# A change to a kernel

A Trainium2 kernel in Tile. Each change is traced through the code before it is run; then its result is given, and at the end why.

## The inputs

From the reference program:

~~~python
D_MODEL = 1024
BATCH = 1
SEQ = 512
DEPTH = 1
D_MIX = 2 * D_MODEL
D_ML = D_MIX // 2
N_ML_HEADS = 4
ML_HEAD_DIM = D_ML // N_ML_HEADS
QK_CONV = 4
ML_CHUNK = 128
D_CV = D_MIX - D_ML
CV_KERNEL = 31
N_IN = 2 * D_ML + D_ML + D_ML + 2 * N_ML_HEADS + 2 * D_CV
D_FF = ((8 * D_MODEL // 3 + 127) // 128) * 128
FFN_KERNEL = 3
N_MOD = 6
EPS = 1e-6
DEPTH_2 = 2
CHUNK = 64
Q_BLOCK = 128
N_MIXERS = 2
FOX_HEADS = 16
FOX_HEAD_DIM = D_MODEL // FOX_HEADS
HGRN_EXPAND = 128
HGRN_HEADS = D_MODEL // HGRN_EXPAND
HGRN_HEAD_DIM = HGRN_EXPAND
D_FF_2 = -(-8 * D_MODEL // (3 * 256)) * 256
N_FOX = (DEPTH_2 + 1) // 2
N_HGRN = DEPTH_2 // 2
_drawn_inputs = setup_inputs
def setup_inputs(seed=0):
    out = dict(first_inputs(seed))
    for name, value in second_inputs(seed + 1).items():
        if name != "x":
            out[name + "_2"] = value
    return out
def setup_inputs(seed=0):
    import zlib
    import numpy as np
    out = dict(_drawn_inputs(seed))
    spreads = {}
    factors = {'qk_conv_b': 8.0,
     'igate_b': 200.0,
     'cv_ln_b': 4.023,
     'ffn_conv_b': 3.252,
     'hgrn_gnorm_2': 133.042}
    for name, (base, spread) in spreads.items():
        noise = np.random.default_rng([zlib.crc32(name.encode()), seed]).standard_normal(out[name].shape)
        drawn = base * np.exp(spread * noise) if base else spread * noise
        out[name] = __import__('jax').numpy.asarray(drawn.astype(out[name].dtype))
    for name, factor in factors.items():
        out[name] = (out[name] * factor).astype(out[name].dtype)
    return out
~~~

## The kernel

This version passes the check below. Parts that the changes do not touch are left out, as marked.

~~~python
from contextlib import contextmanager
import numpy as np
import concourse.bass as bass
import concourse.tile as tile
from concourse import mybir
from concourse.masks import make_identity
F32 = mybir.dt.float32
F32R = mybir.dt.float32r
U8 = mybir.dt.uint8
AF = mybir.ActivationFunctionType
ALU = mybir.AluOpType
PSUM = bass.MemoryType.PSUM
T = 512
HALVES = (slice(0, 256), slice(256, 512))
D = 1024
KB = 8
# ... lines 17 to 22 left out
_PCOLS = [
    ("c", 8), ("ada_b", 48), ("mix_pre_g", 8), ("mix_post_g", 8), ("ffn_pre_g", 8),
# ... lines 25 to 28 left out
PCOL = {}
# ... lines 30 to 38 left out
def units(w, starts):
    kb = w.shape[0] // 128
    u = np.stack([w[:, s:s + 128].reshape(kb, 128, 128).transpose(1, 0, 2) for s in starts])
    return np.ascontiguousarray(u).reshape(len(starts), 128, kb * 128)
def units_tok(w, start):
    u = []
    for g in range(4):
        blk = w[:, start + g * 256:start + (g + 1) * 256].reshape(2, 4, 128, 256)
        u.append(blk.transpose(0, 2, 1, 3).reshape(2, 128, 1024))
# ... lines 48 to 50 left out
def layout(inp):
    g = {k: np.asarray(v) for k, v in inp.items()}
    out = {}
    out["xT"] = np.ascontiguousarray(g["x"][0].reshape(T, KB, 128).transpose(2, 1, 0)).reshape(128, KB * T)
# ... lines 55 to 59 left out
    put("ada_b", cols(g["ada_b"]))
    for n in ("mix_pre_g", "mix_post_g", "ffn_pre_g", "ffn_post_g", "ml_norm_g", "cv_dw_b", "cv_ln_g",
# ... lines 62 to 71 left out
    a = g["ada_w"][0].reshape(KB, 128, 6, 8, 128)
    out["ada0"] = np.ascontiguousarray(a[:, :, 0:2].transpose(3, 1, 0, 2, 4)).reshape(8, 128, 2048)
    out["ada1"] = np.ascontiguousarray(a[:, :, 2:].reshape(KB, 128, 8, 512).transpose(2, 1, 0, 3)).reshape(8, 128, 4096)
    w = g["w_in"][0]
    out["wgate"] = np.ascontiguousarray(w[:, 4096:4104].reshape(KB, 128, 8).transpose(1, 0, 2)).reshape(128, 64)
# ... lines 77 to 84 left out
    def ffn(tag, up, down, first, second):
        out["up" + tag] = units(up, [s for j in range(FFB) for s in (first + 128 * j, second + 128 * j)])
        for i, (c0, n) in enumerate(CHUNKS):
            out["dn%s%d" % (tag, i)] = units(down[c0 * 128:(c0 + n) * 128], seq(0, 8))
    ffn("a", g["ffn_up"][0], g["ffn_down"][0], FFB * 128, 0)
    for i, tag in enumerate("bc"):
        ffn(tag, g["ffn_w_in_2"][i], g["ffn_w_out_2"][i], 0, FFB * 128)
    w = g["fox_w_in_2"][0]
    out["wff"] = np.ascontiguousarray(w[:, 3072:].reshape(KB, 128, FOXH).transpose(1, 0, 2)).reshape(128, 8 * FOXH)
# ... lines 94 to 101 left out
    return out
class Weights:
    def __init__(self, k, names):
        self.k = k
        self.src = [(n, u) for n, order in names for u in order]
        self.raw = []
        self.done = self.taken = 0
        self.ready = []
    def load(self, upto):
        k = self.k
        while len(self.raw) < min(upto, len(self.src)):
            n, u = self.src[len(self.raw)]
            ap = k.A[n]
            t = k.wp.tile([128, 1024], F32, name="w", tag="w", bufs=k.bufs["w"])[:, 0:ap.shape[2]]
            k.nc.sync.dma_start(t, ap[u])
            self.raw.append(t)
    def split(self, upto):
        k, nc = self.k, self.k.nc
        while self.done < min(upto, len(self.src)):
            self.load(self.done + 1)
            raw = self.raw[self.done]
            size = raw.shape[1]
            wh = k.wp.tile([128, 1024], F32R, name="wh", tag="wh", bufs=k.bufs["wh"])[:, 0:size]
            nc.scalar.copy(wh, raw)
            wl = k.wp.tile([128, 1024], F32R, name="wl", tag="wl", bufs=k.bufs["wl"])[:, 0:size]
# ... lines 127 to 132 stand in the diff
            self.load(self.taken + 1 + self.k.load_ahead)
        self.taken += 1
# ... lines 135 to 140 stand in the diff
        self.ss = k.blk("ss")
    def square(self, m, hf):
        k = self.k
        c = slice(0, T) if hf is None else HALVES[hf]
        if m == KB - 1:
            self.last[hf] = k.tmp(shape=[128, 256])
            k.nc.scalar.activation(self.last[hf], self.y[m][:, c], AF.Square)
        else:
            k.square_acc(self.ss[:, c], self.y[m][:, c], m == 0)
    def r(self, hf):
        return self.k.rms(self.ss[:, HALVES[hf]], D, [self.last[hf]])
class Norm:
    def __init__(self, k, g, gn, name=None):
        self.k, self.g, self.gn, self.name = k, g, gn, name
        self.U, self.rb, self.n, self.done = [], {}, [0, 0], set()
        self.ss, self.last, self.box = None, {}, {"r": {}}
    def chain(self, out, hf):
        k = self.k
        yield
        r = out.r(hf)
        yield
        self.out = out
        self.rb[hf] = k.bcast(r)
        while self.n[hf] < KB:
            yield
            self.upto(self.n[hf] + 1, hf)
    def upto(self, n, hf):
        while self.n[hf] < min(n, KB):
            self.block(self.n[hf], hf)
            self.n[hf] += 1
            if self.n[hf] == KB:
                self.k.sides.append(self.pre(hf))
    def block(self, j, hf):
        k, nc, c = self.k, self.k.nc, HALVES[hf]
        x, s = k.X[j][:, c], self.gn[:, j:j + 1]
        k.residual(x, self.out.y[j][:, c], self.rb[hf], self.g[:, j:j + 1])
        if len(self.U) <= j:
            self.U.append((k.blk("U", F32R), k.blk("U", F32R)))
        hi, lo = self.U[j][0][:, c], self.U[j][1][:, c]
        nc.scalar.activation(hi, x, AF.Copy, scale=s)
        k.V.scalar_tensor_tensor(lo, x, s, hi.bitcast(F32), op0=ALU.mult, op1=ALU.subtract)
        if self.ss is None:
            self.ss = k.blk("ss")
        if j == KB - 1:
            self.last[hf] = k.tmp(shape=[128, 256])
            nc.scalar.activation(self.last[hf], x, AF.Square)
        else:
            k.square_acc(self.ss[:, c], x, j == 0)
    def pre(self, hf):
        k, c = self.k, HALVES[hf]
        yield
        r = self.box["r"][hf] = k.rms(self.ss[:, c], D, [self.last[hf]])
        yield
        if "rb" not in self.box:
            self.box["rb"] = k.blk("rb")
        k.nc.scalar.copy(self.box["rb"][:, c], k.bcast(r))
        self.done.add(hf)
    def get(self, kb, hf):
        k = self.k
        while hf not in self.rb:
            k.slot()
        self.upto(kb + 2, hf)
        return self.U[kb]
    def finish(self):
        while len(self.done) < 2:
            self.k.slot()
        if self.name:
            self.k.dump(self.name, self.k.X)
class ModNorm:
    box = None
    def __init__(self, k, g, gain, shift):
        self.k, self.g, self.gain, self.shift = k, g, gain, shift
        self.U, self.rb, self.n, self.ss = [], {}, [0, 0], None
    def chain(self, out, hf):
# ... lines 215 to 218 left out
        rb = k.bcast(r)
        if self.ss is None:
            self.ss = k.blk("ss")
        for j in range(KB):
            x = k.X[j][:, c]
            k.residual(x, out.y[j][:, c], rb, self.g[:, j:j + 1])
            if j == KB - 1:
                last = k.tmp(shape=[128, 256])
                k.nc.scalar.activation(last, x, AF.Square)
            else:
                k.square_acc(self.ss[:, c], x, j == 0)
# ... lines 230 to 232 left out
        r = k.rms(self.ss[:, c], D, [last])
        yield
        rb = k.tmp(shape=[128, 256])
        k.nc.scalar.copy(rb, k.bcast(r))
        self.rb[hf] = rb
    def get(self, kb, hf):
        k, c = self.k, HALVES[hf]
        while hf not in self.rb:
            k.slot()
        while self.n[hf] < min(kb + 2, KB):
            j = self.n[hf]
            t = k.tmp(shape=[128, 256])
            k.V.tensor_mul(t, k.X[j][:, c], self.rb[hf])
            k.V.tensor_scalar(t, t, self.gain[:, j:j + 1], self.shift[:, j:j + 1], op0=ALU.mult, op1=ALU.add)
            if len(self.U) <= j:
                self.U.append((k.blk("U", F32R), k.blk("U", F32R)))
            hi, lo = self.U[j][0][:, c], self.U[j][1][:, c]
            k.nc.scalar.copy(hi, t)
            k.V.tensor_sub(lo, t, hi.bitcast(F32))
            self.n[hf] += 1
        return self.U[kb]
    def finish(self):
        self.k.dump("x1", self.k.X)
class Final:
    def __init__(self, k, g):
        self.k, self.g = k, g
    def chain(self, out, hf):
# ... lines 260 to 263 left out
        rb = k.bcast(r)
        o = k.out.rearrange("p (k t) -> p k t", k=KB)
        for j in range(KB):
            x = k.X[j][:, c]
            k.residual(x, out.y[j][:, c], rb, self.g[:, j:j + 1])
            k.nc.sync.dma_start(o[:, j, c], x)
class Kernel:
    def __init__(self, tc, A, out, dump=None, stop=None):
        self.tc, self.nc, self.A, self.out = tc, tc.nc, A, out
        self.dump_fn, self.stop = dump, stop
        self.V, self.PE = self.nc.vector, self.nc.tensor
        self.load_ahead = 5
        self.posts, self.sides = [], []
        self.waiting = []
        self.maxside, self.rate, self.credit = 2, 1.0, 0.0
    def dump(self, name, tiles):
        if self.dump_fn:
            self.dump_fn(self, name, tiles)
    def blk(self, tag, dt=F32, shape=None):
        return self.bp.tile(shape or [128, T], dt, name=tag, tag=tag, bufs=self.bufs[tag])
    def tmp(self, dt=F32, shape=None):
        return self.blk("t", dt, shape)
    def mm(self, shape=None):
        return self.pp.tile(shape or [128, T], F32, name="mm", tag="mm", bufs=4)
    def ax(self, shape=None):
        return self.pp.tile(shape or [128, T], F32, name="ax", tag="ax", bufs=4)
    def small(self, shape, dt=F32, tag="sm", bufs=6):
        return self.sp.tile(shape, dt, name=tag, tag=tag, bufs=bufs)
    def const(self, shape, name, dt=F32):
        return self.cp.tile(shape, dt, name=name, tag=name)
    def p(self, name, i=0, n=1):
        o, _ = PCOL[name]
        return self.par[:, o + i:o + i + n]
    def post(self, fn, lag=1):
        self.posts.append([lag, fn])
    def slot(self):
        for e in self.posts:
            e[0] -= 1
        while self.posts and self.posts[0][0] < 0:
            self.posts.pop(0)[1]()
        while self.waiting and len(self.sides) < self.maxside:
            self.sides.append(self.waiting.pop(0))
        self.credit += self.rate
        while self.credit >= 1.0:
            self.credit -= 1.0
            for g in list(self.sides):
                if next(g, self) is self:
                    self.sides.remove(g)
            while self.waiting and len(self.sides) < self.maxside:
                self.sides.append(self.waiting.pop(0))
    def fill(self, gen, late=1000000):
        p = self.tc.cur_priority
        self.tc.cur_priority = p + late
        for _ in gen:
            pass
        self.tc.cur_priority = p
    def side(self, gen):
        self.waiting.append(gen)
    def flush_posts(self):
        while self.posts:
            self.posts.pop(0)[1]()
    def drain(self):
        while self.sides or self.waiting:
            self.credit = 0.0
            self.slot()
        self.flush_posts()
    def mm3(self, ps, lhs, rhs, start, stop):
        (lh, ll), (rh, rl) = lhs, rhs
        mm = self.PE.matmul
        mm(ps, lh, rh, start=start, stop=False)
        mm(ps, lh, rl, start=False, stop=False)
        mm(ps, ll, rh, start=False, stop=stop)
    def unit(self, U, evac, lag=1):
        wh, wl = self.W.take()
        ps = self.mm()
        kb = wh.shape[1]
        for k in range(kb):
            self.mm3(ps, (wh[:, k], wl[:, k]), U[k], k == 0, k == kb - 1)
            if k in (2, 5) or k == kb - 1:
                if k == kb - 1:
                    self.post(lambda: evac(ps), lag)
                self.slot()
    def unit_tok(self, U, evac, lag=1):
        ws = [self.W.take(256), self.W.take(256)]
        mm = self.PE.matmul
        for tb in range(4):
            ts = slice(tb * 128, (tb + 1) * 128)
            ps = self.mm([128, 256])
            for k in range(KB):
                wh, wl = ws[k // 4]
                lh, ll = U[k][0][:, ts], U[k][1][:, ts]
                mm(ps, lh, wh[:, k % 4], start=k == 0, stop=False)
                mm(ps, lh, wl[:, k % 4], start=False, stop=False)
                mm(ps, ll, wh[:, k % 4], start=False, stop=k == 7)
                if k in (3, 7):
# ... lines 359 to 371 stand in the diff
                for ps, ev in zip(pss, evacs):
                    self.post(lambda ps=ps, ev=ev: ev(ps), 0)
            self.slot()
    def group_halves(self, norm, evacs, extra=None):
        n = len(evacs)
        ws = [self.W.take(ahead=n if i == 0 else 0, load=i == 0) for i in range(n)]
        pss = [self.mm() for _ in range(n)]
        for hf, c in enumerate(HALVES):
            if hf == 0:
                key = lambda q: (q[0] + 2 * (q[1] == n - 1), q[1])
            else:
                key = lambda q: q if q[0] < 5 else (5 + q[1], q[0])
            seen = -1
            for e, (k, i) in enumerate(sorted(((k, i) for k in range(KB) for i in range(n)), key=key)):
                U = norm.get(k, hf)
                if k > seen:
                    seen = k
                    if extra:
                        extra(k, (U[0][:, c], U[1][:, c]), c)
                self.mm3(pss[i][:, c], (ws[i][0][:, k], ws[i][1][:, k]), (U[0][:, c], U[1][:, c]), k == 0, k == KB - 1)
                if e % n == n - 1:
                    self.slot()
        norm.finish()
        for ps, ev in zip(pss, evacs):
            self.post(lambda ps=ps, ev=ev: ev(ps), 0)
        self.slot()
    def tail(self, F, out, evac, nxt, done=4):
        kb, n = len(F), KB - done
        ws = [self.W.take(ahead=n - 1 if i == 0 else 0, load=i == 0) for i in range(n)]
        pss = [self.mm() for _ in range(n)]
        for hf, c in enumerate(HALVES):
            for i, ((wh, wl), ps) in enumerate(zip(ws, pss)):
                for k in range(kb):
                    self.mm3(ps[:, c], (wh[:, k], wl[:, k]), (F[k][0][:, c], F[k][1][:, c]), k == 0, k == kb - 1)
                    if k == kb - 1:
                        self.post(lambda ps=ps, i=i, hf=hf: evac(done + i, ps, hf), 0 if i == n - 1 else 1)
                    if k in (kb // 2 - 1, kb - 1):
                        self.slot()
            self.sides.append(nxt.chain(out, hf))
    def col_sums(self, ps, ss, more=()):
        src, n = [ss, *more], ps.shape[1]
        for i, a in enumerate(src):
            for tb in range(n):
                self.PE.matmul(ps[:, tb], a[:, tb * 128:(tb + 1) * 128], self.ones[:, 0:ps.shape[2]],
                               start=i == 0 and tb == 0, stop=i == len(src) - 1 and tb == n - 1)
    def rpow(self, v):
        r = self.small([128, v.shape[1]], tag="r")
        self.nc.gpsimd.tensor_tensor(r, v, self.neghalf[:, 0:v.shape[1]], op=ALU.pow)
        return r
    def bcast(self, r):
        n = r.shape[1]
        ps = self.ax([128, n * 128])
        for tb in range(n):
            self.PE.transpose(ps[:, tb * 128:(tb + 1) * 128], r[:, tb:tb + 1].to_broadcast([128, 128]), self.ident)
        return ps
    def rms(self, ss, n, more=()):
        tbs = ss.shape[1] // 128
        ps = self.ax([128, tbs, 128])
        self.col_sums(ps, ss, more)
        v = self.small([128, tbs], tag="v")
        self.V.tensor_scalar(v, ps[:, :, 0], 1.0 / n, EPS, op0=ALU.mult, op1=ALU.add)
        return self.rpow(v)
    def square_acc(self, ss, src, first):
        nc = self.nc
        if first:
            nc.scalar.activation(ss, src, AF.Square)
        else:
            sq = self.tmp(shape=list(src.shape))
            nc.scalar.activation(sq, src, AF.Square)
            self.V.tensor_add(ss, ss, sq)
    def hilo(self, src, tag, tag2=None):
        nc = self.nc
        hi, lo = self.blk(tag, F32R), self.blk(tag2 or tag, F32R)
        nc.scalar.copy(hi, src)
        self.V.tensor_sub(lo, src, hi.bitcast(F32))
        return hi, lo
    def setup(self):
# ... lines 449 to 455 left out
        self.ones = self.const([128, 128], "ones")
        self.V.memset(self.ones, 1.0)
        self.neghalf = self.const([128, 16], "neghalf")
        self.V.memset(self.neghalf, -0.5)
    def load_x(self):
        X = []
        src = self.A["xT"].rearrange("p (k t) -> p k t", k=KB)
        for k in range(KB):
            t = self.blk("X")
            self.nc.sync.dma_start(t, src[:, k])
            X.append(t)
        return X
    def rows_hilo(self, src, tag):
        n = src.shape[0]
        hi, lo = self.blk(tag, F32R, [n, T]), self.blk(tag, F32R, [n, T])
        self.nc.scalar.copy(hi, src)
        self.V.tensor_sub(lo, src, hi.bitcast(F32))
        return hi, lo
    def row_bcast(self, rows, h):
        hi, lo = rows
        n = hi.shape[0]
        ps = self.ax()
        sel = self.identr[0:n, h:h + 1].to_broadcast([n, 128])
        self.PE.matmul(ps, sel, hi, start=True, stop=False)
        self.PE.matmul(ps, sel, lo, start=False, stop=True)
        return ps
    def ada_load(self, j):
        raw = [self.blk("H") for _ in range(4)]
# ... lines 484 to 503 stand in the diff
            t = self.blk(tag)
            self.nc.sync.dma_start(t, self.A["ada1"][i][:, k * 512:(k + 1) * 512])
            raws.append(t)
        acc = self.blk(tag2)
        def work():
            for k in range(KB):
                src = raws[k]
                if k == 0:
                    self.V.tensor_scalar(acc, src, self.cs[:, 0:1], None, op0=ALU.mult)
                else:
                    self.V.scalar_tensor_tensor(acc, src, self.cs[:, k:k + 1], acc, op0=ALU.mult, op1=ALU.add)
                yield
        def fin():
            ps = self.ax([128, 4, 128])
            self.col_sums(ps, acc)
# ... lines 519 to 532 stand in the diff
        nc.scalar.activation(th, half_c, AF.Tanh)
        self.cs = self.const([128, 8], "cs")
        self.V.scalar_tensor_tensor(self.cs, th, 1.0, half_c, op0=ALU.add, op1=ALU.mult)
# ... lines 536 to 572 stand in the diff
        def ev_gt(j):
            def f(ps):
                th_[j] = self.tmp()
                nc.scalar.activation(th_[j], ps, AF.Tanh, scale=0.5)
            return f
        def conv(j):
            y = self.blk("Y")
            nc.scalar.activation(y, G[j], AF.Identity, scale=cvw[:, 240 + j:241 + j], bias=self.p("cv_dw_b", j))
            yield
            for s in range(1, CVK):
                w = (30 - s) * 8 + j
                self.V.scalar_tensor_tensor(y[:, s:], G[j][:, :T - s], cvw[:, w:w + 1], y[:, s:],
                                            op0=ALU.mult, op1=ALU.add)
                yield
            Y.append(y)
            if j == 1:
                ysum.append(self.blk("ss"))
                self.V.tensor_add(ysum[0], Y[0], Y[1])
            elif j > 1:
                self.V.tensor_add(ysum[0], ysum[0], y)
        ysum = []
        mod = self.const([128, 32], "mod")
        fins = []
        def ev_a(j):
            def f(ps):
                g = self.blk("G")
                self.V.scalar_tensor_tensor(g, th_.pop(j), 1.0, ps, op0=ALU.add, op1=ALU.mult)
# ... lines 600 to 608 stand in the diff
                fins.append(self.ada_part(mod, j // 2 - 2, "H", "H"))
        V = [[self.blk("X") for _ in range(2)] for _ in range(4)]
        H = [None] * 8
        qk, tho = {}, {}
        def ev_qk(h, i):
            def f(ps):
                blk = (i // 2) * 8 + h * 2 + i % 2
                w = lambda j: self.p("qk_conv_w", j * 16 + blk)
                t = self.tmp()
                nc.scalar.activation(t, ps, AF.Identity, scale=w(3), bias=self.p("qk_conv_b", blk))
                for s in range(1, 4):
                    self.V.scalar_tensor_tensor(t[:, s:], ps[:, :T - s], w(3 - s), t[:, s:], op0=ALU.mult, op1=ALU.add)
                q = self.blk("Q")
                nc.scalar.activation(q, t, AF.Silu)
                qk[h, i] = q
            return f
        def ev_o(i):
            def f(ps):
                tho[i] = self.blk("Q")
                nc.scalar.activation(tho[i], ps, AF.Tanh, scale=0.5)
            return f
        def ev_v(h):
            def f(tb, ps):
                nc.scalar.copy(V[tb][h // 2][:, (h % 2) * 256:(h % 2) * 256 + 256], ps)
            return f
        for h in range(NH):
            for i in range(4):
                self.unit(U, ev_qk(h, i))
                if h == 1 and i % 2 == 1:
                    fins.pop(0)()
            self.unit_tok(U, ev_v(h))
            self.side(self.ml_head(h, qk, V, tho, H))
# ... lines 641 to 643 left out
        X = self.X = self.load_x()
        def ev_h(n):
            def f(ps):
                mix.y[n] = self.blk("Q")
                nc.scalar.copy(mix.y[n], ps)
            return f
        def getH(k):
            while H[k] is None:
                self.slot()
            return H[k]
        yhl = []
        self.side(self.y_chain(Y, ysum[0], yhl))
        fins.append(self.ada_part(mod, 2, "U", "U"))
        self.group(4, getH, [ev_h(n) for n in range(4)])
        Hs = [getH(k) for k in range(KB)]
        for n in range(4, 8):
            self.unit(Hs, ev_h(n))
            if n == 4:
                fins.append(self.ada_part(mod, 3, "U", "U"))
        g1, sh2, sc2, g2 = [mod[:, i * 8:(i + 1) * 8] for i in range(4)]
# ... lines 664 to 671 left out
        def getY(k):
            while len(yhl) <= k:
                self.slot()
            return yhl[k]
        fins.pop(0)()
        fins.append(self.ada_part(mod, 4, "U", "U"))
        self.group(4, getY, [lambda ps, n=n: ev_y(n, ps, None) for n in range(4)])
        fins.pop(0)()
        fins.append(self.ada_part(mod, 5, "U", "U"))
        def modulation():
# ... lines 682 to 688 left out
            self.V.scalar_tensor_tensor(gp2, sc2, 1.0, self.p("ffn_pre_g", 0, 8), op0=ALU.add, op1=ALU.mult)
        self.sides.append(modulation())
        self.tail(yhl, mix, ev_y, nxt)
        def ada_g2(j):
            if j in (2, 4):
                fins.append(self.ada_part(mod, 5 + j // 2, "G", "Q"))
            if j in (10, 12):
                fins.pop(0)()
# ... lines 697 to 703 left out
    def gate_chain(self, ps):
        nc = self.nc
        g8 = self.blk("Q", shape=[8, T])
        self.V.tensor_scalar(g8, ps, self.p("gate_b")[0:8], None, op0=ALU.add)
        F = self.blk("Q", shape=[8, T])
# ... lines 709 to 715 left out
        psA = self.ax([4, T])
        self.PE.matmul(psA, selI, g8, start=True, stop=False)
        self.PE.matmul(psA, selF, F, start=False, stop=True)
        psF = self.ax([4, T])
        self.PE.matmul(psF, self.ident[0:8, 4:8], F, start=True, stop=True)
        yield
        Ar = self.blk("Q", shape=[4, T])
        self.V.tensor_copy(Ar, psA)
        M = self.blk("Q", shape=[4, T])
        self.V.tensor_tensor_scan(M, Ar, Ar, 0.0, op0=ALU.max, op1=ALU.max)
        mt = self.blk("Q", shape=[4, T])
# ... lines 727 to 729 left out
        self.negM = self.rows_hilo(negM, "rb")
        yield
        yield
        pc = self.ax([128, 2, 4, 4])
        for tb in range(4):
            ts = slice(tb * 128, (tb + 1) * 128)
            self.PE.matmul(pc[:, 0, tb], Ar[:, ts], self.ident[0:4, 0:4], start=True, stop=True)
            self.PE.matmul(pc[:, 1, tb], mt[:, ts], self.ident[0:4, 0:4], start=True, stop=True)
# ... lines 738 to 741 left out
        nc.scalar.activation(self.em2, pc[:, 1], AF.Exp, scale=-2.0)
        self.dump("gates", [Ar, mt])
    def ml_head(self, h, qk, V, tho, H):
# ... lines 745 to 787 left out
        for e in range(2):
# ... lines 789 to 794 left out
            if e:
                yield
                sq = self.tmp()
# ... lines 798 to 809 left out
        self.V.tensor_scalar(d2, d2, EPS, None, op0=ALU.mult)
# ... lines 811 to 814 left out
        rb = self.bcast(r)
# ... lines 816 to 831 left out
    def y_chain(self, Y, ys, out):
        nc = self.nc
        for _ in range(2):
            yield
        mu = self.ax()
        self.PE.matmul(mu, self.ones, ys, start=True, stop=True)
        vs = self.blk("ss")
        for j in range(8):
# ... lines 840 to 843 left out
            else:
                sq = self.tmp()
# ... lines 846 to 849 left out
        rb = self.blk("rb")
# ... lines 851 to 863 left out
        nc.scalar.activation(a, a, AF.Exp, scale=-1.0)
        nc.scalar.activation(a, a, AF.Ln, bias=1.0)
        yield
        b = self.tmp(shape=[n, T])
        self.V.scalar_tensor_tensor(b, x, 0.0, a, op0=ALU.min, op1=ALU.subtract)
# ... lines 869 to 876 left out
        self.V.scalar_tensor_tensor(x, t, g, x, op0=ALU.mult, op1=ALU.add)
    def ffn(self, norm, nxt, beside=lambda j: None):
# ... lines 879 to 881 left out
        acc = out.y
# ... lines 883 to 890 left out
                    self.V.tensor_mul(t, ps, box["rb"])
                nc.scalar.activation(s, t, AF.Silu)
                if box is not None:
                    self.V.tensor_mul(s, s, box["rb"])
# ... lines 895 to 902 left out
        def ev_d(ci, m, ps, hf=None):
# ... lines 904 to 911 left out
        for ci, (c0, n) in enumerate(CHUNKS):
            F = []
# ... lines 914 to 925 left out
            ev = lambda m: lambda ps, ci=ci: ev_d(ci, m, ps)
# ... lines 927 to 936 left out
        nc.scalar.activation(t, ps, AF.Identity, scale=w(2), bias=self.p("ffn_conv_b", b))
# ... lines 938 to 942 left out
    def proj_out(self, O, nxt):
        out = Out(self)
        def ev(m, ps, hf=None):
            c = slice(0, T) if hf is None else HALVES[hf]
            if out.y[m] is None:
                out.y[m] = self.blk("Y")
            self.nc.scalar.copy(out.y[m][:, c], ps[:, c])
            out.square(m, hf)
        def get(k):
            while O[k] is None:
                self.slot()
            return O[k]
        self.group(4, get, [lambda ps, m=m: ev(m, ps) for m in range(4)])
        self.drain()
        self.tail(O, out, ev, nxt)
    def fox(self, norm, nxt):
        nc = self.nc
        U, box = norm.U, norm.box
        wfh, wfl = self.wf
        V = [[self.blk("G") for _ in range(2)] for _ in range(4)]
        qs, ks, O = {}, {}, [None] * 8
        fl = self.ax([FOXH, T])
        def extra(k, u, c):
            self.mm3(fl[:, c], (wfh[:, k], wfl[:, k]), u, k == 0, k == 7)
# ... lines 967 to 969 left out
                self.V.scalar_tensor_tensor(q, ps, -0.125, box["rb"], op0=ALU.mult, op1=ALU.mult)
# ... lines 971 to 975 left out
                self.V.tensor_mul(k, ps, box["rb"])
                ks[p] = k
            return f
        def ev_v(g):
            def f(tb, ps):
                nc.scalar.activation(V[tb][g // 2][:, (g % 2) * 256:(g % 2) * 256 + 256], ps, AF.Copy,
                                     scale=box["r"][tb // 2][:, tb % 2:tb % 2 + 1])
            return f
        self.group_halves(norm, [ev_q(0), ev_k(0), ev_q(1), ev_k(1)], extra=extra)
# ... lines 985 to 996 left out
        self.V.tensor_mul(fl, ps, box["rb"][0:FOXH])
# ... lines 998 to 1003 left out
    def fox_pair(self, p, qs, ks, V, O):
        nc = self.nc
        mm = self.PE.matmul
# ... lines 1007 to 1144 left out
    def hgrn(self, norm, nxt):
        nc = self.nc
        U, box = norm.U, norm.box
        Fs, qs, gs, O = {}, {}, {}, [None] * 8
        V = [[None] * 2 for _ in range(4)]
        def ev_f(h):
            def f(ps):
                t = self.tmp()
                self.V.tensor_mul(t, ps, box["rb"])
                nc.scalar.activation(t, t, AF.Sigmoid)
                f = self.blk("G")
                self.V.tensor_scalar(f, t, self.oml[:, h:h + 1], self.lb[:, h:h + 1], op0=ALU.mult, op1=ALU.add)
                Fs[h] = f
            return f
        def ev_q(h):
            def f(ps):
                q = self.blk("Q")
                self.V.tensor_mul(q, ps, box["rb"])
                qs[h] = q
            return f
        def ev_g(h):
            def f(ps):
                g = self.blk("Q")
                self.V.tensor_mul(g, ps, box["rb"])
# ... lines 1169 to 1171 left out
        def ev_v(g):
            def f(tb, ps):
                if V[tb][g // 2] is None:
                    V[tb][g // 2] = self.blk("Y")
                nc.scalar.activation(V[tb][g // 2][:, (g % 2) * 256:(g % 2) * 256 + 256], ps, AF.Copy,
                                     scale=box["r"][tb // 2][:, tb % 2:tb % 2 + 1])
            return f
        self.group_halves(norm, [ev_f(h) for h in range(4)])
# ... lines 1180 to 1189 left out
    def hgrn_head(self, h, Fs, qs, gs, V, O):
# ... lines 1191 to 1193 left out
        kk, bl = Fs[h], self.blk("Q")
        nc.scalar.activation(bl, kk, AF.Ln)
        self.V.tensor_scalar(kk, kk, -1.0, 1.0, op0=ALU.mult, op1=ALU.add)
        yield
        for tb in range(4):
            ts = slice(tb * 128, (tb + 1) * 128)
            self.V.tensor_tensor_scan(bl[:, ts], self.ones, bl[:, ts], 0.0, op0=ALU.mult, op1=ALU.add)
# ... lines 1201 to 1203 left out
        mm = self.PE.matmul
        pd = self.ax()
        for i in range(4):
            ts = slice(i * 128, (i + 1) * 128)
            mm(pd[:, ts], kk[:, ts], q[:, ts], start=True, stop=True)
        Pd = self.tmp()
        i4 = lambda a: a.rearrange("p (i n) -> p i n", n=128)
        def factors(B):
            v = lambda a: a.rearrange("p (n two b) -> p n two b", two=2, b=B)
            nn = T // (2 * B)
            bm = v(bl)[:, :, 0, B - 1:B].to_broadcast([128, nn, B])
            W = self.tmp()
            self.V.tensor_sub(v(W)[:, :, 0], bm, v(bl)[:, :, 0])
            self.V.tensor_sub(v(W)[:, :, 1], v(bl)[:, :, 1], bm)
            nc.scalar.activation(W, W, AF.Exp)
            return W
        def mult(B, W):
            v = lambda a: a.rearrange("p (n two b) -> p n two b", two=2, b=B)
            self.V.tensor_mul(v(W)[:, :, 0], v(W)[:, :, 0], v(kk)[:, :, 0])
            self.V.tensor_mul(v(W)[:, :, 1], v(W)[:, :, 1], v(q)[:, :, 1])
        def prod(W):
            ps = self.ax()
            for i in range(4):
                ts = slice(i * 128, (i + 1) * 128)
                mm(ps[:, ts], W[:, ts], W[:, ts], start=True, stop=True)
            return ps
        def put(li, B, ps):
            half = lambda a: a.rearrange("p (i n two b) -> p i n two b", i=4, two=2, b=B)[:, :, :, 1]
            self.V.copy_predicated(half(Pd), self.lmask[:, li].rearrange("p (n b) -> p n b", b=B)[:, None]
                                           .to_broadcast([128, 4, 64 // B, B]), half(ps))
        Bs = (64, 32, 16, 8, 4, 2, 1)
        W = factors(Bs[0])
        yield
        self.V.tensor_tensor(i4(Pd), i4(pd), self.ident[:, None, :].to_broadcast([128, 4, 128]), op=ALU.mult)
        ps = None
        for li, B in enumerate(Bs):
            mult(B, W)
# ... lines 1241 to 1244 left out
            ps = prod(W)
            W = Wn
# ... lines 1247 to 1250 left out
        for i in range(3):
            nc.scalar.activation(tile_(EL, i), tile_(bl, i), AF.Exp, scale=-1.0, bias=tot(i))
        nc.scalar.activation(ER[:, 0:384], bl[:, 128:], AF.Exp)
        et = self.small([128, 2], tag="et")
# ... lines 1255 to 1263 left out
        po1 = self.ax([128, 2, 128])
        mm(po1[:, 0], tile_(EL, 0), tile_(ER, 0), start=True, stop=True)
        mm(po1[:, 1], tile_(EL, 2), tile_(ER, 2), start=True, stop=True)
        po2 = self.ax([128, 2, 256])
        for i, l in enumerate((3, 1)):
            for j, r in enumerate((1, 3)):
                mm(po2[:, i, j * 128:(j + 1) * 128], tile_(EL, l), tile_(ER, r), start=True, stop=True)
# ... lines 1271 to 1275 left out
        yield
        while V[3][h // 4] is None or h not in gs:
            yield
        po = self.ax()
        vs = lambda s: V[s][h // 4][:, (h % 4) * 128:(h % 4 + 1) * 128]
        for i in range(4):
            mm(tile_(po, i), vs(i), tile_(Pd, i), start=i == 0, stop=False)
        mm(tile_(po, 1), vs(0), P1[:, 0], start=False, stop=False)
        mm(tile_(po, 3), vs(2), P1[:, 1], start=False, stop=False)
        mm(po[:, 256:], vs(0), P2[:, 0], start=False, stop=False)
        mm(po[:, 256:], vs(1), P2[:, 1], start=False, stop=True)
        yield
        sq = self.tmp()
        nc.scalar.activation(sq, po, AF.Square)
        yield
        r = self.rms(sq, 128)
        yield
        rbo = self.bcast(r)
        yield
        rbs = self.tmp()
        nc.scalar.copy(rbs, rbo)
        o = self.tmp()
        self.V.scalar_tensor_tensor(o, po, self.p("gnorm"), rbs, op0=ALU.mult, op1=ALU.mult)
        self.V.tensor_mul(o, o, gs[h])
        self.dump("hgo%d" % h, [o])
# ... lines 1301 to 1307 stand in the diff
        for h in range(NH):
            names += some("wqk", 4 * h, 4 * h + 4) + some("wv", 2 * h, 2 * h + 2) + some("wo", 2 * h, 2 * h + 2)
        names += every("woh") + every("woy")
        def ffn(tag):
            out = []
            for i, (c0, n) in enumerate(CHUNKS):
                out += some("up" + tag, 2 * c0, 2 * (c0 + n)) + every("dn%s%d" % (tag, i))
            return out
        names += ffn("a") + some("wfqk", 0, 4)
        for p in range(8):
            if p % 2 == 0:
                names += some("wfv", p, p + 2)
            if p >= 2:
                names += some("wfqk", 2 * p, 2 * p + 2)
        names += every("wfo") + ffn("b") + every("whf")
        for h in range(8):
            names += some("whqg", 2 * h, 2 * h + 2)
            if h % 2 == 0:
                names += some("whv", h, h + 2)
        names += every("who") + ffn("c")
        with tc.tile_pool(name="cp", bufs=1) as self.cp, tc.tile_pool(name="sp", bufs=8) as self.sp, \
                tc.tile_pool(name="bp", bufs=1) as self.bp, tc.tile_pool(name="wp", bufs=1) as self.wp, \
                tc.tile_pool(name="pp", bufs=1, space=PSUM) as self.pp, tc.manual_schedule(engines={mybir.EngineType.PE, mybir.EngineType.SP}):
            self.W = Weights(self, names)
            self.setup()
            norm, beside = self.first()
            nxt = Norm(self, self.gm2, self.gains(0, 0), "x2")
            self.ffn(norm, nxt, beside)
            if self.stop == 1:
                return
            norm, nxt = nxt, Norm(self, self.gains(0, 1), self.gains(0, 2), "xmid0")
            self.fox(norm, nxt)
            if self.stop == 2:
                return
            norm, nxt = nxt, Norm(self, self.gains(0, 3), self.gains(1, 0), "xend0")
            self.ffn(norm, nxt)
            if self.stop == 3:
                return
            norm, nxt = nxt, Norm(self, self.gains(1, 1), self.gains(1, 2), "xmid1")
            self.hgrn(norm, nxt)
            if self.stop == 4:
                return
            norm, nxt = nxt, Final(self, self.gains(1, 3))
            self.ffn(norm, nxt)
            self.drain()
def kernel(**inputs):
# ... lines 1354 to 1357 left out
    A = {n: nc.dram_tensor("in_" + n, a.shape, F32, kind="ExternalInput").ap() for n, a in arrays.items()}
    out = nc.dram_tensor("out_0_dram", (128, KB * T), F32, kind="ExternalOutput").ap()
    with tile.TileContext(nc) as tc:
        Kernel(tc, A, out).run()
    r = run_bass_kernel_spmd(nc, [{"in_" + n: a for n, a in arrays.items()}], core_ids=[0])
    y = np.asarray(r.results[0]["out_0_dram"]).reshape(128, KB, T)
    return np.ascontiguousarray(y.transpose(2, 1, 0)).reshape(1, T, D)
~~~

## The check

Each version is built for the chip and then run in the instruction-level simulator with its race detector on. The run must end, and the outputs must be finite and agree with the reference within bounds. A version can fail by a data race, a semaphore race, a deadlock, NaN or inf, wrong values, a read of memory that it has not written, or a refusal by the build. The simulator fills memory that was never written with NaN and refuses most reads of bytes that still belong to an earlier tile. Tile gives a tile its slot at its first write; tiles of one tag take their slots in the order in which the code first writes them, while other ready work may be reordered; a deadlock over slots is found when the kernel is built.

## Change 1, to the kernel above

~~~diff
--- before.py
+++ after.py
@@ -127,6 +127,17 @@
             k.V.tensor_sub(wl, raw, wh.bitcast(F32))
             self.ready.append((wh, wl))
             self.done += 1
+    def take_blocks(self, tag):
+        k = self.k
+        self.load(self.done + 1)
+        raw = self.raw[self.done]
+        parts = []
+        for i in range(2):
+            src = raw[:, i * 512:(i + 1) * 512]
+            parts.append(k.hilo(src, tag))
+        self.done += 1
+        self.taken += 1
+        return Blocks([p[0] for p in parts]), Blocks([p[1] for p in parts])
     def take(self, n=128, ahead=2, load=True):
         self.split(self.taken + 1 + ahead)
         if load:
@@ -135,6 +146,11 @@
         v = lambda t: t.rearrange("p (k n) -> p k n", n=n)
         wh, wl = self.ready.pop(0)
         return v(wh), v(wl)
+class Blocks:
+    def __init__(self, tiles):
+        self.tiles = tiles
+    def __getitem__(self, at):
+        return self.tiles[at[1] // 4][:, at[1] % 4 * 128:at[1] % 4 * 128 + 128]
 class Out:
     def __init__(self, k):
         self.k, self.y, self.last = k, [None] * KB, {}
@@ -359,13 +375,11 @@
                     if k == 7:
                         self.post(lambda tb=tb, ps=ps: evac(tb, ps), lag)
                     self.slot()
-    def group(self, n, get, evacs, kb=KB, extra=None, ahead=1):
+    def group(self, n, get, evacs, kb=KB, ahead=1):
         ws = [self.W.take(ahead=n - 1 + ahead if i == 0 else 0, load=i == 0) for i in range(n)]
         pss = [self.mm() for _ in range(n)]
         for k in range(kb):
             U = get(k)
-            if extra:
-                extra(k, U)
             for (wh, wl), ps in zip(ws, pss):
                 self.mm3(ps, (wh[:, k], wl[:, k]), U, k == 0, k == kb - 1)
             if k == kb - 1:
@@ -484,20 +498,19 @@
         for i in range(4):
             self.nc.sync.dma_start(raw[i], self.A["ada0"][j][:, i * 512:(i + 1) * 512])
         return raw
-    def ada_first(self, j, raw):
-        acc = self.tmp(shape=[128, 256])
-        for k in range(KB):
+    def ada_cols(self, ps, raw):
+        for i in range(2):
+            for k in range(KB):
+                o = k % 2 * 256 + i * 128
+                self.PE.matmul(ps[:, i], raw[k // 2][:, o:o + 128], self.cs[:, k:k + 1].to_broadcast([128, 128]),
+                               start=k == 0, stop=k == KB - 1)
+    def ada_acc(self, acc, raw, ks):
+        for k in ks:
             src = raw[k // 2][:, k % 2 * 256:(k % 2 + 1) * 256]
             if k == 0:
                 self.V.tensor_scalar(acc, src, self.cs[:, 0:1], None, op0=ALU.mult)
             else:
                 self.V.scalar_tensor_tensor(acc, src, self.cs[:, k:k + 1], acc, op0=ALU.mult, op1=ALU.add)
-        ps = self.ax([128, 2, 128])
-        for i in range(2):
-            self.PE.matmul(ps[:, i], acc[:, i * 128:(i + 1) * 128], self.ones, start=True, stop=True)
-        m = self.small([128, 2], tag="m0")
-        self.V.tensor_tensor(m, ps[:, :, 0], self.p("ada_b", 0, 16).rearrange("p (i j) -> p i j", j=8)[:, :, j], op=ALU.add)
-        return m
     def ada_part(self, m, i, tag, tag2):
         raws = []
         for k in range(KB):
@@ -519,14 +532,16 @@
             self.V.tensor_add(m[:, i * 4:(i + 1) * 4], ps[:, :, 0], self.p("ada_b", 16 + i * 4, 4))
         self.fill(work(), 500000)
         return fin
-    def first(self):
-        nc = self.nc
-        wg = self.tmp(shape=[128, 64])
+    def start(self):
+        nc = self.nc
+        wg = self.blk("wg", shape=[128, 64])
         nc.sync.dma_start(wg, self.A["wgate"])
         X = self.load_x()
         raws = [self.ada_load(0)]
-        self.W.load(4)
-        raws += [self.ada_load(1), self.ada_load(2)]
+        self.W.load(1)
+        raws.append(self.ada_load(1))
+        self.W.load(3)
+        raws.append(self.ada_load(2))
         half_c = self.const([128, 8], "half_c")
         self.V.tensor_scalar(half_c, self.p("c", 0, 8), 0.5, None, op0=ALU.mult)
         th = self.const([128, 8], "thc")
@@ -536,37 +551,91 @@
         for name in ("cv_dw_w", "ml_norm_g"):
             w = self.p(name, 0, PCOL[name][1])
             self.V.tensor_scalar(w, w, 0.5, None, op0=ALU.mult)
-        wgh, wgl = self.tmp(F32R, [128, 8, 8]), self.tmp(F32R, [128, 8, 8])
+        wgh, wgl = self.blk("wgs", F32R, [128, 8, 8]), self.blk("wgs", F32R, [128, 8, 8])
         wgv = wg.rearrange("p (k n) -> p k n", n=8)
         nc.scalar.copy(wgh, wgv)
         self.V.tensor_sub(wgl, wgv, wgh.bitcast(F32))
-        ss = self.tmp()
-        for k in range(KB):
+        by_pe = (0,)
+        accs, ms, U = {}, {}, []
+        def acc(j, part):
+            if j < KB and j not in by_pe:
+                if j not in accs:
+                    accs[j] = self.tmp(shape=[128, 256])
+                self.ada_acc(accs[j], raws[j], range(part * 4, part * 4 + 4))
+        def mod(j):
+            ps = self.ax([128, 2, 128])
+            if j in by_pe:
+                self.ada_cols(ps, raws[j])
+            else:
+                for i in range(2):
+                    self.PE.matmul(ps[:, i], accs[j][:, i * 128:(i + 1) * 128], self.ones, start=True, stop=True)
+            m, gp = self.small([128, 2], tag="m0"), self.small([128, 1], tag="gp")
+            self.V.tensor_tensor(m, ps[:, :, 0], self.p("ada_b", 0, 16).rearrange("p (i j) -> p i j", j=8)[:, :, j],
+                                 op=ALU.add)
+            self.V.scalar_tensor_tensor(gp, m[:, 1:2], 1.0, self.p("mix_pre_g", j), op0=ALU.add, op1=ALU.mult)
+            t, hi = self.tmp(), self.blk("U", F32R)
+            nc.scalar.activation(hi, X[j], AF.Identity, scale=gp, bias=m[:, 0:1])
+            nc.scalar.activation(t, X[j], AF.Identity, scale=gp, bias=m[:, 0:1])
+            ms[j] = t, hi
+        def low(j):
+            t, hi = ms.pop(j)
+            lo = self.blk("U", F32R)
+            self.V.tensor_sub(lo, t, hi.bitcast(F32))
+            U.append((hi, lo))
+        def norm(j):
+            if j < KB:
+                self.V.tensor_mul(X[j], X[j], rb)
+        ss, sq = self.blk("ss"), self.tmp()
+        for k in range(KB - 1):
             self.square_acc(ss, X[k], k == 0)
-        r = self.rms(ss, D)
+        nc.scalar.activation(sq, X[KB - 1], AF.Square)
+        r = self.rms(ss, D, [sq])
+        acc(0, 0)
+        acc(0, 1)
         rb = self.tmp()
         nc.scalar.copy(rb, self.bcast(r))
-        U = []
-        def prep(k):
-            m = self.ada_first(k, raws[k])
-            if k + 3 < KB:
-                raws.append(self.ada_load(k + 3))
-            gp = self.small([128, 1], tag="gp")
-            self.V.scalar_tensor_tensor(gp, m[:, 1:2], 1.0, self.p("mix_pre_g", k), op0=ALU.add, op1=ALU.mult)
-            self.V.scalar_tensor_tensor(X[k], X[k], gp, rb, op0=ALU.mult, op1=ALU.mult)
-            h, l = self.blk("U", F32R), self.blk("U", F32R)
-            nc.scalar.activation(h, X[k], AF.Identity, bias=m[:, 0:1])
-            self.V.scalar_tensor_tensor(l, X[k], m[:, 0:1], h.bitcast(F32), op0=ALU.add, op1=ALU.subtract)
-            U.append((h, l))
-        def get(k):
-            if k == 0:
-                prep(0)
-            if k + 1 < KB:
-                prep(k + 1)
-            return U[k]
+        norm(0)
+        mod(0)
+        norm(1)
+        ws = [self.W.take(ahead=0, load=False)]
+        acc(1, 0)
+        low(0)
+        acc(1, 1)
         gates = self.ax([8, T])
-        def extra(k, u):
-            self.mm3(gates, (wgh[:, k], wgl[:, k]), u, k == 0, k == 7)
+        pss = [self.mm() for _ in range(4)] + [self.ax() for _ in range(2)]
+        lag = (0, 0, 0, 1, 2, 3)
+        for s in range(KB + 3):
+            todo = [(i, s - d) for i, d in enumerate(lag) if 0 <= s - d < KB]
+            if s < 5:
+                if s == 0:
+                    ws += [self.W.take(ahead=0, load=False) for _ in range(2)]
+                elif s == 1:
+                    ws.append(self.W.take(ahead=0, load=False))
+                elif s < 4:
+                    ws.append(self.W.take_blocks("Y"))
+            if s + 3 < KB:
+                raws.append(self.ada_load(s + 3))
+                if s < 3:
+                    self.W.load(s + 4)
+            def run(part):
+                for i, k in part:
+                    wh, wl = ws[i]
+                    self.mm3(pss[i], (wh[:, k], wl[:, k]), U[k], k == 0, k == KB - 1)
+            if s < KB:
+                self.mm3(gates, (wgh[:, s], wgl[:, s]), U[s], s == 0, s == KB - 1)
+            run(todo[:2])
+            if s + 1 < KB:
+                mod(s + 1)
+                norm(s + 2)
+                acc(s + 2, 0)
+                low(s + 1)
+                acc(s + 2, 1)
+            run(todo[2:])
+        return U, gates, pss
+    def first(self):
+        nc = self.nc
+        with self.tc.manual_schedule(engines={mybir.EngineType.DVE, mybir.EngineType.Activation}):
+            U, gates, pss = self.start()
         G, Y = [], []
         cvw = self.p("cv_dw_w", 0, 248)
         th_ = {}
@@ -600,9 +669,11 @@
                 G.append(g)
                 self.fill(conv(j))
             return f
-        self.group(4, get, [ev_gt(0), ev_a(0), ev_gt(1), ev_a(1)], extra=extra, ahead=0)
+        for ps, ev in zip(pss, [ev_gt(0), ev_a(0), ev_gt(1), ev_a(1), ev_gt(2), ev_a(2)]):
+            self.post(lambda ps=ps, ev=ev: ev(ps), 0)
+        self.slot()
         self.side(self.gate_chain(gates))
-        for j in range(2, 8):
+        for j in range(3, 8):
             self.unit(U, ev_gt(j))
             self.unit(U, ev_a(j))
             if j in (4, 6):
@@ -1301,7 +1372,7 @@
         O[h] = self.hilo(o, "H")
     def run(self):
         tc, nc = self.tc, self.nc
-        self.bufs = {"w": 3, "wh": 4, "wl": 4, "X": 8, "U": 16, "Y": 8, "G": 8, "Q": 8, "H": 16, "t": 8, "rb": 2, "ss": 3}
+        self.bufs = {"w": 3, "wh": 4, "wl": 4, "X": 8, "U": 16, "Y": 8, "G": 8, "Q": 8, "H": 16, "t": 8, "rb": 2, "ss": 3, "wg": 1, "wgs": 2}
         every = lambda n: [(n, range(self.A[n].shape[0]))]
         some = lambda n, a, b: [(n, range(a, b))]
         names = every("wglu")
~~~

### Trace

1. Hunks in order.
- `take_blocks` and `Blocks`: a weight unit is split into four [128,512] F32R tiles of a given tag.
- `group`: loses `extra`.
- `ada_first` becomes `ada_cols` (PE sums over k) and `ada_acc` (DVE sums over k).
- `start`: `wg`/`wgs` tags, reordered loads.
- `start` body: DVE and Activation also in `manual_schedule`, six accumulators (4 `mm`, 2 `ax`), lags 0,0,0,1,2,3.
- `first`: six posts, and the unit loop begins at j=3.
- `bufs`: two new tags.

2. Weight bookkeeping. `w` has 3 slots. `W.load(1)` and `W.load(3)` load units 0, 1, 2. The take before the loop runs `split(1)`, freeing raw 0. At s=0 two takes split units 1 and 2, and then `load(4)` fetches unit 3. At s=1 the take splits unit 3, and `load(5)` fetches unit 4. At s=2 `take_blocks` consumes raw[4], and `load(6)` fetches unit 5. At s=3 it consumes raw[5]. Each DMA is issued one step ahead of its reader, into a slot whose reader is already in the code. At the end done=6, taken=6 and `ready` is empty, so the next `take` at j=3 gets unit 6. The former order was gt0, a0, gt1, a1, then pairs; six units match gt0 to a2.

3. Does `Blocks` index correctly? `wh[:, k]` passes (slice, k). At k=0 it gives tile 0 columns 0:128, at k=3 columns 384:512, at k=4 tile 1 columns 0:128, at k=7 tile 1 columns 384:512. That equals `v(wh)[:, k]`. `hilo` does the same copy and subtraction as `split`, with F32R outputs. Tag `Y` has 8 slots and two units use 2*2*2 = 8. `wh` and `wl` have 4 each, with four takes live.

4. Can `Y` deadlock with `conv`? `conv(0)` is traced after the post and `slot()`, hence after the last matmul that reads a block (s=10, i=5, k=7). That matmul waits on no later `Y` tile. The blocks are released and conv tiles follow in tag order.

5. Tag `H`: `ada_load` takes 4 of 16 slots. Loads 0, 1, 2, then load 3 at s=0, fill it. Load 4 at s=1 waits for raws[0], read by `ada_cols` in `mod(0)` before the loop. Load 5 at s=2 waits for raws[1], read by `acc(1, 0)` and `acc(1, 1)` before the loop. Load 6 at s=3 waits for raws[2], read at s=0. Load 7 at s=4 waits for raws[3], read at s=1. In SP order none of these waits for something behind it. `acc(s + 2, ...)` needs raws up to s+2, while the list reaches s+3. At s=6, j=8 is stopped by `j < KB`.

6. `ada_cols` arithmetic. Layout `ada0` puts k, then i, then 128 columns, so k*256+i*128 falls in raw[k//2] at `k % 2 * 256 + i * 128`. At k=5, i=1: raw[2], offset 384, correct. The product sums raw[p,m]*cs[p,k] over p and, through accumulation, over k. Each output column carries the wanted sum and `ps[:, :, 0]` reads it. The moving operand is a step-0 fp32 broadcast in SBUF with 128 columns, and the output takes 1 KiB of one bank.

7. Does the second group's start harm the first? The Trainium skill's PSUM page says a `first_mm` matmul clears the bits of the whole bank but not the data. Group i=0 has finished all eight k before i=1 starts, so its data stays. In `rms(ss, D, [sq])`, only i=0, tb=0 has start; other columns find clear bits and overwrite, then the `sq` pass adds. Blocks 0 to 6 are in `ss` and block 7 in `sq`, all eight once.

8. PSUM slots. `mm`: four accumulators, 4 slots. `ax`: the rms tile is freed by the `v` read, the bcast tile by the copy to `rb`, and `mod(0)` by its DVE read. Then gates (s=0), pss[4] (first write s=2) and pss[5] (first write s=3) stay live: three slots. The fourth serves `mod(1)` to `mod(7)` in turn. `mod(4)` at s=3 is written before pss[5]: gates, pss[4], mod(4), pss[5] make four. `mod(5)` at s=4 waits for the DVE read of `mod(4)`, which needs only the PE result already issued. No cycle appears. Different live tiles keep different banks, so interleaved groups do not clear one another.

9. Engine order cycles. PE at step s: gates with U[s], todo[:2], mod(s+1), todo[2:]. DVE at step s: splits, the mod(s+1) reads, norm(s+2), acc(s+2, 0), low(s+1), acc(s+2, 1). PE mod(s+1) needs accs[s+1], made at step s-1 (accs[1] before the loop). PE U[s] needs `low(s)` from step s-1. DVE mod(s+1) waits for PE work that needs only earlier DVE work. ACT writes t and hi after gp and X[s+1]; `norm(1)` is before the loop and `norm(s + 2)` one step ahead. Each edge points backwards.

10. Loop ends. At s=0 todo has i=0,1,2 with k=0. At s=3 i=5 starts with ws[5] appended in that step. At s=8 todo is i=3 (k=7), 4 (k=6), 5 (k=5). At s=10 only i=5, k=7, with stop. All 8 values of k reach each accumulator once.

11. Tag `t`, 8 slots: square temporaries are freed by the additions, and `sq` by rms. Thereafter `rb`, two accs and one or two `t` are live. `U` ends with 16 tiles for 16 slots, used until the last unit as before. `ss` has 3 slots, with one released after rms.

12. Values. `norm` multiplies X by rb, then both activations compute X*gp+m from the same inputs. `lo = t - hi` is the rounding remainder. rb enters once. X[j] is squared before `norm(j)` overwrites it; Tile orders that write after the read. Scale and bias are [128,1] SBUF operands, legal for ACT.

13. Evacuation. Six posts with lag 0 all fire in one `slot()`, in order gt, a, gt, a, gt, a, so `th_.pop(j)` finds its entry. Three `th_` tiles fit in `t`. Gates is read at the head of `gate_chain`, ahead of psA and psF, and pss[4], pss[5] are already evacuated in code order. The chain then has 5*2*3 = 30 slots of units.

14. Space: `wg` adds 256 B and `wgs` 512 B per partition. The total cannot be formed because constants are left out. Removed `extra` callers: the printed `group` calls pass none, and `group_halves` keeps its own. Whether nested `manual_schedule` adds to the outer engine set is not printed; data dependencies are tracked either way.

15. Weighing. No printed line yields a fault. The riskiest access is the reuse of `Y` for weights beside seven-at-most live PSUM tiles plus one rotating `ax` slot; step 4's trace order and step 8's count close both. The remaining risk is the nested scheduling context and the unseen space total. The forecast is a pass.

Verdict before the run: it passes the check (chance of passing: 83 in 100).

### Result

The version passed the check.

## Why change 1 passed

A near version deadlocked:

~~~text
DeadlockException: Deadlock detected!
Tile wh_750 (needed by I-751, InstTensorCopy from kernel.py::125) is waiting for a slot of tag 'wh' (without tag= or offset=, a tile's tag is its name) of pool 'wp' (bufs=4); all of that tag's slots are held by wh_216, wh_238, wh_242, wh_291.
Tile w_303 (needed by I-304, InstDMACopy from kernel.py::116) is waiting for a slot of tag 'w' (without tag= or offset=, a tile's tag is its name) of pool 'wp' (bufs=3); all of that tag's slots are held by w_297, w_299, w_301.
If the tiles on a line above must be live at the same time, raise bufs= for their tag or give some of them another tag.
  line 1431, in kernel: with tile.TileContext(nc) as tc:
~~~

From that version to this one:

~~~diff
--- before.py
+++ after.py
@@ -611,5 +611,5 @@
                     ws += [self.W.take(ahead=0, load=False) for _ in range(2)]
                 elif s == 1:
-                    ws.append(self.W.take(ahead=0))
+                    ws.append(self.W.take(ahead=0, load=False))
                 elif s < 4:
                     ws.append(self.W.take_blocks("Y"))
~~~

The place most easily broken is the SP order of the DMAs while PE, SP, DVE and Activation are all manually scheduled. In loop steps 0 to 3 `raws.append(self.ada_load(s + 3))` follows the weight takes. Any weight load traced before it must not need a slot whose reader comes after the `acc` that consumes those raws.

The near version's `take(ahead=0)` at `s == 1` also ran `self.load(self.taken + 1 + self.k.load_ahead)`. With `taken` at 3 that is `load(9)`, so units 4 to 8 go into three `w` slots. Unit 7 needs unit 4 read at s=2, and unit 8 needs unit 5 read at s=3. `ada_load(4)` is behind unit 8 on SP, yet `acc(4, 0)` at s=2 needs it and stands ahead of the s=3 `take_blocks` on DVE. The cycle closes.

The message fits: `w_303` is likely unit 8, and `w_297, w_299, w_301` units 5, 6 and 7. `wh_750` is likely a later take, blocked because the four `wh` tiles held cannot finish their matmuls.

With `load=False`, only `self.W.load(s + 4)` fetches here: `load(5)` at s=1 and `load(6)` at s=2, after `ada_load`, each into a slot whose reader is already traced. The rule comes from the code and the message.

On a chip. No chip run of this version is shown, and a pass in the simulator leaves that open.

The trace in hindsight. The forecast was right. Step 2 decided it by counting `load(5)` and `load(6)` into slots "whose reader is already in the code"; step 5 did the same for `H`.

Step 8 is false twice. "The fourth serves `mod(1)` to `mod(7)` in turn": two `ax` slots or more stay open to them until pss[5] is first written at s=3, after `mod(4)`. "needs only the PE result already issued": in manual DVE order the read of `mod(4)` also stands behind the s=3 `take_blocks`, which needs unit 5's DMA.

Step 9 left SP out of its edges, and step 15 named `Y` as riskiest, though the near version broke on `w`. Step 14 rested on unprinted constants and nesting of `manual_schedule`; the pass settles that the build accepts both.

To carry over. When weight prefetch and other DMAs share a manually ordered queue, check for each load that the reader freeing its slot does not come after work that needs a DMA traced behind that load, and count what a default such as `load=True` fetches.
